# A change to a kernel

A Trainium2 kernel in Tile. Each change is traced through the code before it is run; then its result is given, and at the end why.

## The inputs

From the reference program:

~~~python
D_MODEL = 1024
BATCH = 1
SEQ = 256
DEPTH = 1
D_MIX = D_MODEL
D_CONV = D_MIX // 2
CONV_GROUPS = 8
D_GLA = D_MIX - D_CONV
GLA_HEADS = 4
HEAD_V = D_GLA // GLA_HEADS
HEAD_K = HEAD_V // 2
D_GLA_K = GLA_HEADS * HEAD_K
GATE_RANK = 16
GATE_NORMALIZER = 16.0
CHUNK = 64
D_FF = 2816
CONV_WIDTH = 3
EPS = 1e-6
SPLIT_SIZES = (D_CONV, D_CONV, D_CONV,
               D_GLA_K, D_GLA_K, D_GLA, D_GLA,
               GATE_RANK, GATE_RANK)
D_IN = sum(SPLIT_SIZES)
QBLK = 128
P_DIM = 256
MLA_HEADS = 8
Q_LORA = 256
KV_LORA = 128
NOPE_D = 64
ROPE_D = 32
V_D = 64
ROPE_THETA = 10000.0
ML_HEADS = 4
ML_HD = 128
ML_W = ML_HEADS * ML_HD
CONV_K = 4
MIX_W = MLA_HEADS * V_D + ML_W
IN_W = Q_LORA + KV_LORA + ROPE_D + ML_W + ML_W + ML_HEADS + ML_HEADS
N_GROUPS = 4
EXPERTS_PER_GROUP = 8
N_EXPERTS = N_GROUPS * EXPERTS_PER_GROUP
TOP_K = 2
D_EXPERT = 256
MOE_BLK = 128
_drawn_inputs = setup_inputs
def setup_inputs(seed=0):
    out = dict(first_inputs(seed))
    for name, value in second_inputs(seed + 1).items():
        if name != "x":
            out[name + "_2"] = value
    return out
def setup_inputs(seed=0):
    import zlib
    import numpy as np
    out = dict(_drawn_inputs(seed))
    spreads = {}
    factors = {'gate_bias_fwd': 2.871,
     'gate_bias_bwd': 2.804,
     'q_norm_g_2': 8.0,
     'kv_norm_g_2': 7.984,
     'conv_b_2': 3.882,
     'b_igate_2': 64.0,
     'mh_norm_g_2': 13.791,
     'ml_skip_2': 24.863,
     'b_router_group_2': 64.0,
     'b_router_expert_2': 42.057,
     'norm_ple_g_2': 64.0,
     'norm_ffn_g_2': 6.189}
    for name, (base, spread) in spreads.items():
        noise = np.random.default_rng([zlib.crc32(name.encode()), seed]).standard_normal(out[name].shape)
        drawn = base * np.exp(spread * noise) if base else spread * noise
        out[name] = jnp.asarray(drawn.astype(out[name].dtype))
    for name, factor in factors.items():
        out[name] = (out[name] * factor).astype(out[name].dtype)
    return out
~~~

## The kernel

This version passes the check below. Parts that the changes do not touch are left out, as marked.

~~~python
import math
from contextlib import ExitStack
import numpy as np
import concourse.bass as bass
import concourse.tile as tile
from concourse import mybir
FT = mybir.dt.float32
FR = mybir.dt.float32r
BF = mybir.dt.bfloat16
I32 = mybir.dt.int32
U32 = mybir.dt.uint32
AF = mybir.ActivationFunctionType
OP = mybir.AluOpType
AX = mybir.AxisListType
PSUM = bass.MemoryType.PSUM
T = 256
D = 1024
KT = 8
FF = 22
EPS = 1e-6
LAG = 2
COLS = {}
def _col_layout():
    at = 0
    for name, n in (("g_mix", 8), ("g_mix_post", 8), ("g_ffn", 8), ("g_ffn_post", 8), ("conv_a", 12),
                    ("gate_bias", 4), ("head_norm", 1), ("conv_ffn", 132), ("g_mix2", 8), ("g_q", 2),
                    ("g_kv", 1), ("conv_w", 16), ("conv_b", 4), ("mh_norm", 4), ("ml_skip", 4),
                    ("g_moe", 8), ("g_ple", 8), ("gate_if", 2), ("rope", 4), ("slot", 16)):
        COLS[name] = (at, n)
        at += n
    return at
NCOL = _col_layout()
class Act:
    SETS = {AF.Exp: "natural_log_exp_and_others", AF.Ln: "natural_log_exp_and_others", AF.Silu: "silu_and_others",
            AF.Tanh: "silu_and_others", AF.Sin: "silu_and_others"}
    def __init__(self, tc):
        self.tc, self.eng = tc, tc.nc.scalar
        self.dma_start = self.eng.dma_start
        self.now, self.users, self.load, self.block = None, [], None, None
    def order(self, later, earlier):
        self.tc.add_manual_dep(later, earlier.name, mybir.DependencyInfo(mybir.DependencyClass.NoSync,
                                                                         mybir.DependencyReason.DATA), reason="table set")
    def table(self, name):
        b = self.tc.nc.cur_bb
        if b is not self.block:
            self.block, self.users, self.load = b, [], None
        if name != self.now:
            ld = self.eng.preload_act_table_set(name).ins
            for u in self.users:
                self.order(ld, u)
            self.now, self.users, self.load = name, [], ld
    def activation(self, out, in_, func, **kw):
        name = self.SETS.get(func)
        if name:
            self.table(name)
        i = self.eng.activation(out, in_, func, **kw)
        if name:
            if self.load is not None:
                self.order(i.ins, self.load)
            self.users.append(i.ins)
        return i
class Kern:
    def __init__(self, ctx, tc, I, out, dump=None):
        self.ctx, self.tc, self.I, self.out, self.dump = ctx, tc, I, out, dump
        self.nc = tc.nc
        self.V, self.A, self.PE, self.SP, self.G = self.nc.vector, Act(tc), self.nc.tensor, self.nc.sync, self.nc.gpsimd
    def col(self, name, i=0, rows=slice(None)):
        at, n = COLS[name]
        return self.cols[rows, at + i:at + i + 1]
    def copy_r(self, out, in_, scale=1.0):
        self.A.activation(out, in_, AF.Copy, scale=scale)
    def split(self, hl, src, scale=None):
        if scale is None:
            self.A.activation(hl[:, 0], src, AF.Copy)
            self.V.tensor_tensor(hl[:, 1], src, hl[:, 0].bitcast(FT), op=OP.subtract)
        else:
            self.A.activation(hl[:, 0], src, AF.Copy, scale=scale)
            self.V.scalar_tensor_tensor(hl[:, 1], src, scale, hl[:, 0].bitcast(FT), op0=OP.mult, op1=OP.subtract)
    def mm3(self, ps, wH, wL, xH, xL, first, last):
        mm = self.PE.matmul
        mm(ps, wH, xH, start=first, stop=False, skip_group_check=True)
        mm(ps, wH, xL, start=False, stop=False, skip_group_check=True)
        mm(ps, wL, xH, start=False, stop=last, skip_group_check=True)
    def mm(self, ps, lhsT, rhs, first=True, last=True):
        self.PE.matmul(ps, lhsT, rhs, start=first, stop=last, skip_group_check=True)
    def rsqrt(self, out, src):
        self.A.activation(out, src, AF.Ln, bias=self.epsc[:, 0:1])
        self.A.activation(out, out, AF.Exp, scale=-0.5)
    def acc(self, name="acc"):
        return self.pp.tile([128, 512], FT, name=name, tag="acc", bufs=4)
    def bank(self, name="mm"):
        return self.pp.tile([128, 512], FT, name=name, tag="mm", bufs=4)
    def stream_init(self, raw, hl):
        self.raw_bufs, self.hl_bufs = raw, hl
        self.pages, self.where = [], []
        self.n_load = self.n_prep = self.n_take = 0
        self.raw_t, self.hl_t = {}, {}
    def stream_add(self, dram, n_units):
        for u in range(n_units):
            if u % 2 == 0:
                self.pages.append((dram[u // 2], min(2, n_units - u)))
            self.where.append((len(self.pages) - 1, u % 2))
    def _load(self):
        j = self.n_load
        if j < len(self.pages):
            src, n = self.pages[j]
            t = self.wring.tile([128, 2048], FT, name="raw", tag="raw", bufs=self.raw_bufs)
            self.SP.dma_start(t[:, 0:n * 1024], src[:, 0:n * 1024])
            self.raw_t[j] = t
            self.n_load += 1
    def _prep(self):
# ... lines 112 to 115 left out
        hl = self.wring.tile([128, 2, 1024], FR, name="hl", tag="hl", bufs=self.hl_bufs)
# ... lines 117 to 119 left out
        if i == self.pages[pg][1] - 1:
            del self.raw_t[pg]
            while self.n_load < min(len(self.pages), pg + 1 + self.raw_bufs):
                self._load()
    def take(self):
        u = self.n_take
        while self.n_prep <= u:
            self._prep()
        self.n_take += 1
        return self.hl_t.pop(u)
    def pump(self):
        while self.n_prep < min(self.n_take + self.hl_bufs - 1, len(self.where)):
            self._prep()
    def strips(self, extra=None, bank=None):
        bank = bank or self.bank
        ps = [bank(), bank()]
        for j in range(4):
            w = self.take().rearrange("p a (k n) -> p a k n", k=2)
            for k in range(2):
# ... lines 139 to 141 left out
                for s in range(4):
                    ms = slice(s * 128, (s + 1) * 128)
                    self.mm3(ps[s // 2][:, (s % 2) * T:(s % 2 + 1) * T], w[:, 0, k, ms], w[:, 1, k, ms],
                             self.xH[:, kt], self.xL[:, kt], kt == 0 and s % 2 == 0, kt == KT - 1)
            self.pump()
        return [p.rearrange("p (a t) -> p a t", a=2) for p in ps]
    def rows_product(self, acc, hls, acts, first, last):
        for b in range(4):
            for i, (hl, a) in enumerate(zip(hls, acts)):
                for s in range(2):
                    ms = slice((2 * b + s) * 128, (2 * b + s + 1) * 128)
                    self.mm3(acc[b][:, s * T:(s + 1) * T], hl[:, 0, ms], hl[:, 1, ms], a[:, 0], a[:, 1],
                             first and i == 0 and s == 0, last and i == len(hls) - 1)
    def run(self):
        tc, nc, ctx = self.tc, self.nc, self.ctx
        self.const = ctx.enter_context(tc.tile_pool(name="const", bufs=1))
        self.pp = ctx.enter_context(tc.tile_pool(name="psum", bufs=1, space=PSUM))
        self.wring_cm = tc.tile_pool(name="wring", bufs=1, side="right")
# ... lines 160 to 165 left out
        self.lp = ctx.enter_context(tc.tile_pool(name="long", bufs=1, reuse_waits="tile"))
        with tc.tile_pool(name="b1", bufs=1) as self.b1:
            bm_cm = tc.tile_pool(name="bm", bufs=1)
# ... lines 169 to 178 left out
    def consts(self):
        nc, V, A, G = self.nc, self.V, self.A, self.G
        c = self.const
        jp = self.bm.tile([128, 128], I32, name="jp")
        G.iota(jp, pattern=[[1, 128]], base=0, channel_multiplier=-1)
        self.ident = c.tile([128, 128], FT, name="ident")
        V.tensor_scalar(self.ident, jp, 0, None, op0=OP.is_equal)
        self.ident1 = self.bm.tile([128, 128], FT, name="ident1")
        V.tensor_scalar(self.ident1, self.ident, 1.0, None, op0=OP.add)
        self.upper = c.tile([128, 128], I32, name="upper")
        V.tensor_scalar(self.upper, jp, 0, None, op0=OP.is_gt)
        self.ones = c.tile([128, 128], FT, name="ones")
        G.memset(self.ones, 1.0)
        self.onesh = c.tile([128, 128], FT, name="onesh")
        G.memset(self.onesh, 1.0 / 128)
    def mixer(self, bm_cm):
        nc, V, A, G, PE, SP = self.nc, self.V, self.A, self.G, self.PE, self.SP
        I, b1, c, bm = self.I, self.b1, self.const, self.bm
        mm, mm3, col = self.mm, self.mm3, self.col
        self.cols = c.tile([128, NCOL], FT, name="cols")
        xT = self.xT = c.tile([128, KT, T], FT, name="xT", tag="c8")
        lr_raw = bm.tile([128, KT, 32], FT, name="lr_raw")
        gup = bm.tile([128, 512], FT, name="gup")
# ... lines 202 to 210 left out
        self.onesD = c.tile([128, 128], FT, name="onesD")
        G.memset(self.onesD, 1.0 / D)
        self.epsc = c.tile([128, 2], FT, name="epsc")
        G.memset(self.epsc[:, 0:1], EPS)
        G.memset(self.epsc[:, 1:2], 1.0)
        xHL = self.lp.tile([128, 2, KT, T], FR, name="xHL", tag="hlA")
        sq = b1.tile([128, KT, T], FT, name="sq", tag="w8", bufs=3)
        lrw = bm.tile([128, 2, KT, 32], FR, name="lrw")
# ... lines 219 to 231 left out
        rb = bm.tile([128, T], FT, name="rb")
        rb2 = bm.tile([128, T], FT, name="rb2")
        rb_b2 = rb[:, None, :].to_broadcast([128, 2, T])
        rb2_b2 = rb2[:, None, :].to_broadcast([128, 2, T])
        lrT = bm.tile([128, T], FT, name="lrT")
        V.memset(lrT, 0.0)
        p_lr = self.acc()
        def lr(kt):
            mm3(p_lr[0:32, 0:T], lrw[:, 0, kt], lrw[:, 1, kt], xH[:, kt], xL[:, kt], kt == 0, kt == KT - 1)
# ... lines 241 to 249 left out
        q = bm.tile([128, 2, T], FT, name="q")
        k = bm.tile([128, 2, T], FT, name="k")
# ... lines 252 to 254 left out
        mn = bm.tile([128, 4, T], FT, name="mn", tag="g4", bufs=6)
        e = bm.tile([128, 4, T], FT, name="e", tag="g4", bufs=6)
        cum = bm.tile([128, 4, 2, 128], FT, name="cum", tag="g4", bufs=6)
        cm = bm.tile([128, 4, 2, 128], FT, name="cm", tag="g4", bufs=6)
        ep = bm.tile([128, 4, T], FT, name="ep", tag="g4", bufs=6)
        en = bm.tile([128, 4, T], FT, name="en", tag="g4", bufs=6)
        fac = bm.tile([128, 4], FT, name="fac")
        qd = bm.tile([128, 2, 2, T], FT, name="qd", tag="m4", bufs=5)
        kd = bm.tile([128, 2, 2, T], FT, name="kd", tag="m4", bufs=5)
        for s in range(4):
            src = ppre[s // 2][:, (s % 2) * T:(s % 2 + 1) * T]
            A.activation(e[:, s], src, AF.Abs, bias=col("gate_bias", s))
            V.tensor_scalar(mn[:, s], src, col("gate_bias", s), 0.0, op0=OP.add, op1=OP.min)
        A.activation(e, e, AF.Exp, scale=-1.0)
        A.activation(e, e, AF.Ln, bias=self.epsc[:, 1:2])
# ... lines 270 to 301 left out
        rcol = bm.tile([128, 2], FT, name="rcol")
        v = bm.tile([128, 2, 512], FT, name="v", tag="m4", bufs=5)
# ... lines 304 to 307 left out
        at = bm.tile([128, 2, 2, 2, 128], FT, name="at")
# ... lines 309 to 320 left out
        ktok = bm.tile([128, 4, 128], FT, name="ktok")
# ... lines 322 to 328 left out
        sgo = bm.tile([128, 4, T], FT, name="sgo", tag="m4", bufs=5)
        for g, pg in enumerate(self.strips()):
            V.tensor_tensor(sgo[:, 2 * g:2 * g + 2], pg, rb_b2, op=OP.mult)
        st = bm.tile([128, 4, T], FT, name="st", tag="m4", bufs=5)
# ... lines 333 to 345 left out
        yHL = self.lp.tile([128, 2, KT, T], FR, name="yHL", tag="hlB")
        cvt = lambda n: bm.tile([128, 2, T], FT, name=n, tag="cv", bufs=5)
        def conv_out(i0, u, pb):
            a = cvt("ca")
            for i in range(2):
                A.activation(a[:, i], u[:, i], AF.Copy, scale=col("conv_a", 4 + i0 + i))
                V.scalar_tensor_tensor(a[:, i, 1:], u[:, i, :-1], col("conv_a", i0 + i), a[:, i, 1:], op0=OP.mult,
                                       op1=OP.add)
                V.scalar_tensor_tensor(a[:, i, :-1], u[:, i, 1:], col("conv_a", 8 + i0 + i), a[:, i, :-1], op0=OP.mult,
                                       op1=OP.add)
            V.tensor_tensor(a, a, rb_b2, op=OP.mult)
            V.tensor_tensor(a, pb, a, op=OP.mult)
            self.split(yHL[:, :, i0:i0 + 2], a)
# ... lines 359 to 364 left out
        osq = bm.tile([128, 4, T], FT, name="osq", tag="g4", bufs=6)
        ro = bm.tile([128, 4, T], FT, name="ro", tag="g4", bufs=6)
        ob = bm.tile([128, 4, T], FT, name="ob", tag="g4", bufs=6)
# ... lines 368 to 398 left out
        xHL = self.lp.tile([128, 2, KT, T], FR, name="xHL2", tag="hlA")
# ... lines 400 to 403 left out
    def boundary(self, acc, xT, g_post, g_next, xHL):
        V, A, b1, mm, col = self.V, self.A, self.b1, self.mm, self.col
        sq = b1.tile([128, KT, T], FT, name="sqy", tag="w8", bufs=3)
        y = b1.tile([128, KT, T], FT, name="yg", tag="w8", bufs=3)
# ... lines 408 to 415 left out
        r = b1.tile([128, T], FT, name="rp", tag="rp", bufs=2)
        self.rsqrt(r, ps[:, 0:T])
        rb = r[:, None].to_broadcast([128, 2, T])
        self.sq = b1.tile([128, KT, T], FT, name="sqx", tag="w8", bufs=3)
# ... lines 420 to 427 left out
    def norm_factor(self, out):
        ps = self.bank()
        for kt in range(KT):
            self.mm(ps[:, 0:T], self.onesD, self.sq[:, kt], kt == 0, kt == KT - 1)
        self.rsqrt(out, ps[:, 0:T])
    def feed_forward(self):
        V, A, b1, mm, col, tc = self.V, self.A, self.b1, self.mm, self.col, self.tc
        ff_cm = tc.tile_pool(name="ff", bufs=1, reuse_waits="tile")
        ff = ff_cm.__enter__()
        self.b2c_cm = tc.tile_pool(name="b2c", bufs=1, side="right", reuse_waits="tile")
        self.b2c = self.b2c_cm.__enter__()
        r2 = b1.tile([128, T], FT, name="rn", tag="rp", bufs=2)
        acc = [self.acc() for _ in range(4)]
        NG = FF // 2
        aHL = {}
        for n in range(NG + 1):
            if n < NG:
# ... lines 445 to 448 left out
                u = ff.tile([128, 4, T], FT, name="fu", tag="fu", bufs=2)
                w = ff.tile([128, 4, T], FT, name="fw", tag="fw", bufs=2)
# ... lines 451 to 463 left out
                aHL[n] = ff.tile([128, 2, 2, T], FR, name="aHL", tag="aHL", bufs=3)
                self.split(aHL[n], u[:, 2:4])
            if n:
                a = aHL.pop(n - 1)
                if n == NG:
                    self.rows_product(acc, [self.take(), self.take()], [a[:, :, 0], a[:, :, 1]], False, True)
                    self.pump()
                else:
                    for j in range(2):
                        self.rows_product(acc, [self.take()], [a[:, :, j]], n == 1 and j == 0, False)
                        self.pump()
            if n == 2:
# ... lines 476 to 478 left out
        self.r3 = self.b2c.tile([128, T], FT, name="r3")
        self.x2T = self.xT
        xHL = self.lp.tile([128, 2, KT, T], FR, name="x2HL", tag="hlA")
# ... lines 482 to 485 left out
    def bcast_rows(self, ap, n, rows=128):
        return bass.AP(tensor=ap.tensor, offset=ap.offset, ap=[[0, rows], [1, n]])
    def consts2(self, ff):
        V, A, G, SP, c, b2c, I, col = self.V, self.A, self.G, self.SP, self.const, self.b2c, self.I, self.col
        self.w_m = b2c.tile([128, 3, 4, 128], FT, name="w_m")
        SP.dma_start(self.w_m, I["w_m"])
        self.wr = c.tile([128, KT, 36], FT, name="wr")
        SP.dma_start(self.wr, I["w_r"])
        self.br = c.tile([128, 36], FT, name="br")
        SP.dma_start(self.br, self.bcast_rows(I["b_r"], 36))
        at = COLS["g_moe"][0]
        V.tensor_tensor(self.wr, self.wr, self.cols[:, at:at + KT, None].to_broadcast([128, KT, 36]), op=OP.mult)
        r = slice(64, 128)
        pi_ = ff.tile([128, T], I32, name="pos_i", tag="cv", bufs=3)
        G.dma_start(pi_[r], self.bcast_rows(I["pos"], T, 64))
        cs = self.cs = b2c.tile([128, T], FT, name="cs")
        G.memset(cs[0:64], 1.0)
        ang = ff.tile([128, T], FT, name="ang", tag="cv", bufs=3)
        kk = ff.tile([128, T], FT, name="kk", tag="cv", bufs=3)
# ... lines 505 to 509 left out
        for cc in (6.28125, 0.0019350051879882812, 3.0199159795074593e-07):
            V.scalar_tensor_tensor(ang[r], kk[r], -cc, ang[r], op0=OP.mult, op1=OP.add)
        V.tensor_scalar(ang[r], ang[r], col("rope", 2, r), 3.1415925, op0=OP.add, op1=OP.min)
        V.tensor_scalar(ang[r], ang[r], -3.1415925, None, op0=OP.max)
        A.activation(cs[r], ang[r], AF.Sin)
        V.tensor_scalar(cs[r], cs[r], col("rope", 3, r), None, op0=OP.mult)
        tri = self.tri = b2c.tile([128, 384], FT, name="tri")
# ... lines 517 to 520 left out
        sel = self.sel = b2c.tile([128, 4, 128], FT, name="sel")
# ... lines 522 to 524 left out
        rep = self.rep = b2c.tile([128, 64], FT, name="rep")
# ... lines 526 to 528 left out
        mrow = self.mrow = b2c.tile([128, 128], BF, name="mrow")
        mcol = self.mcol = b2c.tile([128, 2, 512], BF, name="mcol")
# ... lines 531 to 535 left out
        self.rows = b2c.tile([128, 3, T], FT, name="rows")
        G.memset(self.rows, 0.0)
    def block2(self):
        tc, nc, c = self.tc, self.nc, self.const
        V, A, G, PE, SP, I = self.V, self.A, self.G, self.PE, self.SP, self.I
        mm, mm3, col = self.mm, self.mm3, self.col
        lp = self.lp
        b2_cm = tc.tile_pool(name="b2", bufs=1, reuse_waits="tile")
# ... lines 544 to 547 left out
        rr = b2.tile([128, 2, T], FT, name="rr")
        cHL = b2.tile([128, 2, 3, T], FR, name="cHL")
        fz, iz, fe, bb, ur = [b2.tile([128, T], FT, name=n, tag="k1", bufs=5) for n in ("fz", "iz", "fe", "bb", "ur")]
        pHL = b2.tile([128, 2, 2, T], FR, name="pHL")
        xm = b2.tile([128, 4, T + 3], FT, name="xm")
        qT = b2.tile([128, 8, T], FT, name="qT")
        kT = b2.tile([128, 8, T], FT, name="kT")
        first_p = [b2.tile([128, 512], FT, name="p", tag="p", bufs=5)]
        first_pt = [b2.tile([128, 384], FT, name="pt", tag="pt", bufs=3)]
        va = b2.tile([128, 2, 512], FT, name="va")
        first_mx = [b2.tile([128, 2, 4], FT, name="mx", tag="mx", bufs=6)]
        pmi, pcq = self.strips()
        self.norm_factor(r3)
        cc = b2.tile([128, 3, T], FT, name="cc", tag="a4", bufs=2)
        csq = b2.tile([128, 3, T], FT, name="csq", tag="a4", bufs=2)
# ... lines 563 to 584 left out
        V.tensor_tensor(ur[64:128], ur[64:128], cs[64:128], op=OP.mult)
        V.tensor_scalar(fz[g], fz[g], col("gate_if", 1, g), 0.0, op0=OP.add, op1=OP.min)
        V.tensor_tensor_scan(out=bb[g], data0=fz[g], data1=fe[g], initial=0.0, op0=OP.add, op1=OP.subtract)
        V.scalar_tensor_tensor(rows[g, 0], iz[g], col("gate_if", 0, g), bb[g], op0=OP.add, op1=OP.subtract)
# ... lines 589 to 595 left out
        xc = b2.tile([128, 4, T], FT, name="xc")
        sz = b2.tile([128, 4, T], FT, name="sz")
# ... lines 598 to 635 left out
        yHL = lp.tile([128, 2, KT, T], FR, name="yHL2", tag="hlA")
        SC = 1.0 / math.sqrt(96)
        def soft(t, h0):
            n = 4 if t == 0 else 2
            ks = 128 * (t + 1)
            ps = self.bank()
# ... lines 642 to 645 left out
            mx = first_mx.pop() if first_mx else b2.tile([128, 2, 4], FT, name="mx", tag="mx", bufs=6)
            V.tensor_reduce(mx[:, 0, 0:n], pv, axis=AX.X, op=OP.max)
            V.tensor_scalar(mx[:, 0, 0:n], mx[:, 0, 0:n], -SC, None, op0=OP.mult)
            p = first_p.pop() if first_p else b2.tile([128, 512], FT, name="p", tag="p", bufs=5)
# ... lines 650 to 655 left out
        def attend(hp, p0, p1):
            po = self.acc()
            for s in range(2):
# ... lines 659 to 663 left out
                pt = first_pt.pop() if first_pt else b2.tile([128, 384], FT, name="pt", tag="pt", bufs=3)
                if s:
                    A.activation(pt, ps[:, 0:384], AF.Copy)
                else:
                    V.tensor_copy(pt, ps[:, 0:384])
                r = slice(64 * s, 64 * s + 64)
# ... lines 670 to 673 left out
        mq = b2.tile([128, 4, T], FT, name="mq", tag="a4", bufs=2)
        mk = b2.tile([128, 4, T], FT, name="mk", tag="a4", bufs=2)
        mv = b2.tile([128, 2, 4, 129], FT, name="mv")
        G.memset(mv[:, :, :, 128:129], 1.0)
        def ml_qk():
            for n, dst in ((0, mq), (1, mk)):
                for h in range(4):
                    if h % 2 == 0:
                        ps = self.bank()
                    mm(ps[:, (h % 2) * T:(h % 2 + 1) * T], w_m[:, n, h], xc[:, h])
                    if h % 2:
                        A.activation(dst[:, h - 1:h + 1], ps.rearrange("p (a t) -> p a t", a=2), AF.Copy)
            for h in range(4):
                V.tensor_scalar(xc[:, h], xc[:, h], col("ml_skip", h), None, op0=OP.mult)
        gc = b2.tile([128, 2, 2, 4], FT, name="gc")
        def ml_v():
            for t in range(2):
                ps = self.bank()
                for h in range(4):
                    mm(ps[:, h * 128:(h + 1) * 128], xm[:, h, 3 + t * 128:3 + (t + 1) * 128], w_m[:, 2, h])
                A.activation(mv[:, t, :, 0:128], ps.rearrange("p (h e) -> p h e", h=4), AF.Copy)
            pco = self.bank()
            for n, r in ((0, 0), (1, 2)):
                for t in range(2):
                    PE.transpose(pco[:, (2 * n + t) * 128:(2 * n + t + 1) * 128], rows[:, r, t * 128:(t + 1) * 128],
                                 self.ident)
            V.tensor_copy(gc.rearrange("p n t h -> p (n t) h"), pco.rearrange("p (a k) -> p a k", a=4)[:, :, 32:36])
        ams = {}
        def ml_scores(h):
# ... lines 703 to 707 left out
            w = b2.tile([128, 384], FT, name="mw", tag="mw", bufs=2)
# ... lines 709 to 712 left out
            am = ams[h] = b2.tile([128, 384], FT, name="am", tag="am", bufs=3)
            V.scalar_tensor_tensor(am, ps[:, 0:384], 128.0 ** -0.5, w, op0=OP.mult, op1=OP.mult)
        def ml_out(hp):
            pn = [self.bank(), self.bank()]
            dn = b2.tile([128, 4], FT, name="dn", tag="dn", bufs=2)
            st = b2.tile([128, 4, 6], FT, name="bst", tag="bst", bufs=2)
            mv_ = b2.tile([128, 4, 2], FT, name="bmv", tag="bmv", bufs=2)
            vr = b2.tile([128, 4], FT, name="vr", tag="vr", bufs=2)
            hn = b2.tile([128, 2, 2, 128], FT, name="hn", tag="hn", bufs=2)
            for t in range(2):
                for i in range(2):
                    h = 2 * hp + i
                    am = ams[h]
                    parts = [(am[:, 0:128], 0)] if t == 0 else [(am[:, 128:T], 0), (am[:, T:384], 1)]
                    for j, (a, s) in enumerate(parts):
                        mm(pn[t][:, i * 129:(i + 1) * 129], a, mv[:, s, h], j == 0, j == len(parts) - 1)
# ... lines 729 to 752 left out
            o = b2.tile([128, 2, T], FT, name="mo", tag="mo")
# ... lines 754 to 776 left out
        p3 = soft(0, 4)
        attend(1, p0, p2)
        p4, p5 = soft(1, 4), soft(1, 6)
        ml_v()
        ml_scores(0)
        attend(2, p3, p4)
        ml_scores(1)
        attend(3, p3, p5)
        ml_out(0)
        ml_scores(2)
        ml_scores(3)
        ml_out(1)
        b2_cm.__exit__(None, None, None)
        self.ring = self.ctx.enter_context(tc.tile_pool(name="ring", bufs=1, reuse_waits="tile"))
        self.load_pages(1 + self.NR)
        acc = [[self.acc() for n in range(2)] for t in range(2)]
        for t in range(2):
            for kt in range(KT):
                mm(acc[t][kt // 4][:, (kt % 4) * 128:(kt % 4 + 1) * 128], x2T[:, kt, t * 128:(t + 1) * 128], self.ident,
                   kt % 4 == 0, False)
        for kts in [(kt,) for kt in range(5)] + [(5, 6, 7)]:
            hls = [self.take() for _ in kts]
            for t in range(2):
                ts = slice(t * 128, (t + 1) * 128)
                for n in range(2):
                    ns = slice(n * 512, (n + 1) * 512)
                    for hl, kt in zip(hls, kts):
                        mm3(acc[t][n], yHL[:, 0, kt, ts], yHL[:, 1, kt, ts], hl[:, 0, ns], hl[:, 1, ns], False,
                            kt == KT - 1)
            self.pump()
        self.x3_ps = acc
        self.b2c_cm.__exit__(None, None, None)
        self.wring_cm.__exit__(None, None, None)
        if self.dump == "x3":
            x3 = c.tile([128, 2, D], FT, name="x3", tag="c8")
            for t in range(2):
                for n in range(2):
                    V.tensor_copy(x3[:, t, n * 512:(n + 1) * 512], acc[t][n])
            SP.dma_start(self.out, x3)
            return
        self.moe()
    NR, NX = 11, 4
    def page_init(self):
        self.n_page = 0
        self.page2 = self.lp.tile([128, 2, 2048], FT, name="pg2", tag="hlB")
        self.pl = self.page2[:, 0].rearrange("p (t n) -> p t n", t=2)
        self.pT = self.page2[:, 0, 1536:].rearrange("p (k t) -> p k t", k=2)
        self.SP.dma_start(self.pT, self.I["pT"])
        self.todo = [(2 * g + e, j) for g in range(16) for j in range(3) for e in range(2)]
        self.epages = {}
    def page(self, src, dt=FT):
        j = self.n_page % (2 + self.NR + self.NX)
        self.n_page += 1
        if j == 0:
            if dt != FT:
                return self.page(src, dt)
            t = self.page2[:, 1]
        elif j < 1 + self.NR:
            t = self.ring.tile([128, 2048], dt, name="pg", tag=f"pg{j}")
        elif j < 1 + self.NR + self.NX:
            t = self.mp.tile([128, 2048], dt, name="px", tag=f"px{j}")
        else:
            t = self.const.tile([128, 2048], dt, name="pc", tag="c8")
        if src is not None:
            self.SP.dma_start(t, src)
        return t
    def load_pages(self, n):
        while self.todo and self.n_page < n:
            e, j = self.todo.pop(0)
            self.epages[e, j] = self.page(self.I["we"][3 * e + j])
    def rsqrt_col(self, pool, out, x, n):
        V = self.V
        yi = pool.tile([128, n], I32, name="rs_i", tag="rs_i", bufs=2)
        t = pool.tile([128, n], FT, name="rs_t", tag="rs_t", bufs=2)
        V.tensor_scalar(yi, x.bitcast(I32), 1, None, op0=OP.logical_shift_right)
        V.tensor_scalar(yi, yi, -1, 0x5f3759df, op0=OP.mult, op1=OP.add)
        y = yi.bitcast(FT)
        for i in range(3):
            V.tensor_tensor(t, y, y, op=OP.mult)
            V.scalar_tensor_tensor(t, t, -0.5, x, op0=OP.mult, op1=OP.mult)
            V.scalar_tensor_tensor(out, t, 1.5, y, op0=OP.add, op1=OP.mult)
            y = out
    def moe(self):
        tc, nc, c, lp = self.tc, self.nc, self.const, self.lp
        V, A, G, PE, SP, I = self.V, self.A, self.G, self.PE, self.SP, self.I
        mm, mm3, col = self.mm, self.mm3, self.col
        ctx = self.ctx
        mp = self.mp = ctx.enter_context(tc.tile_pool(name="moe", bufs=1, side="right", reuse_waits="tile"))
        pages, load_pages = self.epages, self.load_pages
        load_pages(1 + self.NR + self.NX)
        ic = mp.tile([128, T], FT, name="ic")
        G.iota(ic.rearrange("p (e r) -> p e r", e=4), pattern=[[256, 4], [1, 64]], base=0, channel_multiplier=0,
               allow_small_or_imprecise_dtypes=True)
        ie = mp.tile([128, 32], FT, name="ie")
        G.iota(ie, pattern=[[256, 32]], base=0, channel_multiplier=0, allow_small_or_imprecise_dtypes=True)
        ig = mp.tile([128, 8], FT, name="ig")
        G.iota(ig, pattern=[[1024, 8]], base=0, channel_multiplier=0, allow_small_or_imprecise_dtypes=True)
        rev = mp.tile([128, 32], FT, name="rev")
        G.iota(rev, pattern=[[-1, 32]], base=32, channel_multiplier=0, allow_small_or_imprecise_dtypes=True)
        upb = mp.tile([128, 128], BF, name="upb")
        V.tensor_copy(upb, self.upper)
        onb = mp.tile([128, 128], BF, name="onb")
        V.memset(onb, 1.0)
        x3 = c.tile([128, 2, D], FT, name="x3", tag="c8")
        hr = lp.tile([128, 2, 2, D], FR, name="hr", tag="hlA")
        ss = mp.tile([128, 4], FT, name="ss")
        xt = mp.tile([128, 2, KT, 128], FT, name="x3T", tag="xg", bufs=2)
        lg = mp.tile([128, 2, 36], FT, name="lg")
        rt = [mp.tile([128, 10], FT, name="rt", tag=f"rt{t}") for t in range(2)]
        oh = mp.tile([128, 2, 2, 32], FT, name="oh")
        pk = mp.tile([128, 2, 32], BF, name="pk")
        r4 = mp.tile([128, 2], FT, name="r4")
        for t in range(2):
            for n in range(2):
# ... lines 891 to 893 left out
                sqj = mp.tile([128, 512], FT, name="sqj", tag="gh", bufs=2)
# ... lines 895 to 916 left out
        cw = mp.tile([128, 5, 2], FT, name="cw")
        rk = mp.tile([128, 2, 32], FT, name="rk")
        V.tensor_tensor(rk, prk[:, 0:64].rearrange("p (t e) -> p t e", t=2), ie[:, None].to_broadcast([128, 2, 32]),
                        op=OP.add)
        jo = mp.tile([128, 2, 2, 32], FT, name="jo")
# ... lines 922 to 935 left out
        mxi = mp.tile([128, 1], I32, name="mxi")
        V.tensor_reduce(rt[0][:, 0:1], pmx[:, 0:32], axis=AX.X, op=OP.max)
        V.tensor_copy(mxi, rt[0][:, 0:1])
        cg = mp.tile([128, 2, 2, 8], FT, name="cg")
        load_pages(2 + self.NR + self.NX)
        identR = c.tile([128, 128], FR, name="identR", tag="upper")
        V.tensor_copy(identR, self.ident)
# ... lines 943 to 945 left out
        def gather_prep(b):
            gh = mp.tile([128, 2, T], FR, name="gh", tag="gh", bufs=2)
            for t in range(2):
                c0, c1 = (cg[:, n, t, b:b + 1] if b else cw[:, n, t:t + 1] for n in range(2))
                V.tensor_scalar(gh[:, t], ic, c0, None, op0=OP.is_equal)
                V.scalar_tensor_tensor(gh[:, t], ic, c1, gh[:, t].bitcast(FT), op0=OP.is_equal, op1=OP.add)
            xgs[b] = (gh, mp.tile([128, KT, T], FT, name="xg", tag="xg", bufs=2))
        def gather(b, k2):
            gh, xg = xgs[b]
            ps = self.bank()
            for k in range(2):
                kt = 2 * k2 + k
                ks = slice(kt * 128, (kt + 1) * 128)
                for t in range(2):
                    for s in range(2):
                        mm(ps[:, k * T:(k + 1) * T], hr[:, s, t, ks], gh[:, t], t + s == 0, t + s == 2)
                if k:
                    A.activation(xg[:, kt], ps[:, k * T:(k + 1) * T], AF.Copy, scale=col("g_moe", kt))
                else:
                    V.tensor_scalar(xg[:, kt], ps[:, k * T:(k + 1) * T], col("g_moe", kt), None, op0=OP.mult)
        def scatter_prep(g):
            gt = mp.tile([128, T], FR, name="gt", tag="gt", bufs=2)
            ws = mp.tile([128, 4], FT, name="wsl", tag="wsl", bufs=3)
            pid = col("slot", g)
            V.tensor_scalar(gt, rowb[:, 0], pid, None, op0=OP.is_equal)
            V.scalar_tensor_tensor(gt, rowb[:, 1], pid, gt.bitcast(FT), op0=OP.is_equal, op1=OP.add)
            jk = mp.tile([128, T], FT, name="jk", tag="jkk")
            for n in range(2):
                V.scalar_tensor_tensor(jk, rowb[:, n], pid, rowb[:, 2 + n], op0=OP.is_equal, op1=OP.mult,
                                       accum_out=ws[:, n:n + 1])
            V.tensor_tensor(ws[:, 2:3], ws[:, 0:1], ws[:, 1:2], op=OP.add)
            V.scalar_tensor_tensor(jk, gt.bitcast(FT), 1.0, rowb[:, 4], op0=OP.mult, op1=OP.mult, accum_out=ws[:, 3:4])
            gts[g] = (gt, ws[:, 2:3], ws[:, 3:4])
        ys = {}
        def up(g):
            xg = xgs[g // 2][1]
            ps = self.bank()
            for kt in range(KT):
                for e in range(2):
                    w = pages[2 * g + e, kt // 4].rearrange("p (k n) -> p k n", k=4)
                    s0 = (g % 2) * 128 + 64 * e
                    mm(ps[64 * e:64 * e + 64], xg[:, kt, s0:s0 + 64], w[:, kt % 4], kt == 0, kt == KT - 1)
            return ps
        def glu(g, ps):
            a = mp.tile([128, T], FT, name="ea", tag="ea")
            A.activation(a, ps[:, 0:T], AF.Silu, scale=gts[g][2])
            V.scalar_tensor_tensor(a, ps[:, T:2 * T], gts[g][2], a, op0=OP.mult, op1=OP.mult)
            return a
        def act_t(a):
            ps = self.bank()
            for f in range(2):
                PE.transpose(ps[:, f * 128:(f + 1) * 128], a[:, f * 128:(f + 1) * 128], self.ident)
            at = mp.tile([128, 2, 128], FT, name="eat", tag="eat")
            V.tensor_copy(at, ps[:, 0:T].rearrange("p (f s) -> p f s", f=2))
            return at
        def down(g, at):
            gt, ws = gts[g][:2]
            yh = mp.tile([128, 2, D], FR, name="yh", tag="yh", bufs=1)
            for n in range(2):
                ps = self.bank()
                ns = slice(n * 512, (n + 1) * 512)
                for f in range(2):
                    for e in range(2):
                        w = pages[2 * g + e, 2].rearrange("p (f n) -> p f n", f=2)
                        mm(ps[64 * e:64 * e + 64], at[:, f, 64 * e:64 * e + 64], w[:, f, ns], f == 0, f == 1)
                A.activation(yh[:, 0, ns], ps, AF.Copy, scale=ws)
                V.scalar_tensor_tensor(yh[:, 1, ns], ps, ws, yh[:, 0, ns].bitcast(FT), op0=OP.mult, op1=OP.subtract)
            ys[g] = yh
        def scatter(g):
            gt, yh = gts.pop(g)[0], ys.pop(g)
            for t in range(2):
                for n in range(2):
                    for s in range(2):
                        mm(acc[t][n], gt[:, t * 128:(t + 1) * 128], yh[:, s, n * 512:(n + 1) * 512], False,
                           g == 15 and s == 1)
        gather_prep(0)
        for k2 in range(4):
            gather(0, k2)
        V.tensor_tensor(cg, cw[:, 0:2, :, None].to_broadcast([128, 2, 2, 8]),
                        ig[:, None, None].to_broadcast([128, 2, 2, 8]), op=OP.subtract)
        pu = up(0)
        rowb = mp.tile([128, 5, T], FT, name="rowb", tag="rowb")
        dg = mp.tile([128, 2, 5, 128], FT, name="dg", tag="yh")
        pr = [self.bank(), self.bank()]
        for t in range(2):
            V.tensor_tensor(dg[:, t], self.ident[:, None].to_broadcast([128, 5, 128]),
                            cw[:, :, t, None].to_broadcast([128, 5, 128]), op=OP.mult)
            mm(pr[0], self.ones, dg[:, t, 0:4].rearrange("p n k -> p (n k)"))
            A.activation(rowb[:, 0:4, t * 128:(t + 1) * 128], pr[0].rearrange("p (n k) -> p n k", n=4), AF.Copy)
            if t == 0:
                pr[0] = self.bank()
            mm(pr[1][:, t * 128:(t + 1) * 128], self.ones, dg[:, t, 4])
        A.activation(rowb[:, 4], pr[1][:, 0:T], AF.Copy)
        for t in range(2):
            for n in range(2):
                for s in range(2):
                    mm(acc[t][n], identR, hr[:, s, t, n * 512:(n + 1) * 512], s == 0, False)
        scatter_prep(0)
        for g in range(16):
            b = g // 2 + 1
            if g % 2 == 0 and b < 8:
                gather_prep(b)
            a = glu(g, up(g) if g else pu)
            if g and g != 12:
                scatter(g - 1)
            if b < 8:
                gather(b, 2 * (g % 2))
            at = act_t(a)
            if b < 8:
                gather(b, 2 * (g % 2) + 1)
            down(g, at)
            if g == 11:
                scatter(11)
                self.overflow(acc, hr, cw, rowb, mxi)
            if g < 15:
                scatter_prep(g + 1)
            load_pages(6 * g + 6 + 2 + self.NR + self.NX + (3 if g >= 11 else 0))
        wpg = [self.page(I["wpg"][j]) for j in range(4)]
        scatter(15)
        self.tail(acc, wpg)
    def route(self, t, lg, rt, oh, pk, rev):
        V, mp = self.V, self.mp
        gl = lg[:, 32:36]
        eq = mp.tile([128, 36], FT, name="eq", tag="eq", bufs=2)
        lm = mp.tile([128, 32], FT, name="lm", tag="lm", bufs=2)
        V.tensor_reduce(rt[:, 0:1], gl, axis=AX.X, op=OP.max)
        V.scalar_tensor_tensor(eq[:, 32:36], gl, rt[:, 0:1], rev[:, 0:4], op0=OP.is_equal, op1=OP.mult)
        V.tensor_reduce(rt[:, 9:10], eq[:, 32:36], axis=AX.X, op=OP.max)
        V.tensor_scalar(eq[:, 32:36], eq[:, 32:36], rt[:, 9:10], 1.0, op0=OP.is_equal, op1=OP.subtract)
        V.scalar_tensor_tensor(lm.rearrange("p (g e) -> p g e", g=4), eq[:, 32:36, None].to_broadcast([128, 4, 8]), 1e30,
                               lg[:, 0:32].rearrange("p (g e) -> p g e", g=4), op0=OP.mult, op1=OP.add)
        for n in range(2):
            m = rt[:, 1 + n:2 + n]
            V.tensor_reduce(m, lm, axis=AX.X, op=OP.max)
            V.scalar_tensor_tensor(eq[:, 0:32], lm, m, rev, op0=OP.is_equal, op1=OP.mult)
            V.tensor_reduce(rt[:, 9:10], eq[:, 0:32], axis=AX.X, op=OP.max)
            V.tensor_scalar(oh[:, n], eq[:, 0:32], rt[:, 9:10], None, op0=OP.is_equal)
            if n == 0:
                V.scalar_tensor_tensor(lm, oh[:, 0], -3e30, lm, op0=OP.mult, op1=OP.add)
        V.tensor_tensor(pk, oh[:, 0], oh[:, 1], op=OP.add)
        V.tensor_tensor(rt[:, 3:4], rt[:, 2:3], rt[:, 1:2], op=OP.subtract)
        V.tensor_scalar(rt[:, 4:8], gl, rt[:, 0:1], None, op0=OP.subtract)
    def overflow(self, acc, hr, cw, rowb, mxi):
        tc, nc, mp = self.tc, self.nc, self.mp
        V, A, G, PE, SP, I = self.V, self.A, self.G, self.PE, self.SP, self.I
        mm, col = self.mm, self.col
        NS = 96
        most = nc.values_load(mxi[0:1, 0:1], min_val=0, max_val=T)
        pg = [self.page(None) for _ in range(3)]
        with tc.If(most > 64):
            ids = self.const.tile([128, 2 * NS + 2], FT, name="ids", tag="wr")
            G.iota(ids[:, 0:2 * NS], pattern=[[1, 2 * NS]], base=64, channel_multiplier=0,
                   allow_small_or_imprecise_dtypes=True)
            G.iota(ids[:, 2 * NS:], pattern=[[NS, 2]], base=64, channel_multiplier=1, allow_small_or_imprecise_dtypes=True)
            with tc.For_i(0, 32, 1) as e:
                for j in range(3):
                    SP.dma_start(pg[j], I["we"][bass.ds(e * 3 + j, 1)].rearrange("o p n -> p (o n)"))
                gh = mp.tile([128, 2, 2 * NS], FR, name="gho", tag="gh", bufs=2)
                for t in range(2):
                    V.tensor_scalar(gh[:, t], ids[:, 0:2 * NS], cw[:, 0, t:t + 1], None, op0=OP.is_equal)
                    V.scalar_tensor_tensor(gh[:, t], ids[:, 0:2 * NS], cw[:, 1, t:t + 1], gh[:, t].bitcast(FT),
                                           op0=OP.is_equal, op1=OP.add)
                xg = mp.tile([128, KT, 2 * NS], FT, name="xgo", tag="xg", bufs=2)
                for kt in range(KT):
                    ps = self.bank()
# ... lines 1111 to 1115 left out
                for q in range(2):
# ... lines 1117 to 1120 left out
                    gt = mp.tile([128, T], FR, name="gto", tag="gt", bufs=2)
                    jk = mp.tile([128, T], FT, name="jko", tag="jkk")
                    ws = mp.tile([128, 4], FT, name="wso", tag="wsl", bufs=3)
# ... lines 1124 to 1132 left out
                    a = mp.tile([128, T], FT, name="eao", tag="ea")
# ... lines 1134 to 1138 left out
                    at = mp.tile([128, 2, NS], FT, name="eato", tag="eat")
                    V.tensor_copy(at, pt[:, 0:2 * NS].rearrange("p (f s) -> p f s", f=2))
                    yh = mp.tile([128, 2, D], FR, name="yho", tag="yh", bufs=1)
# ... lines 1142 to 1156 left out
    def tail(self, acc, wpg):
        lp, mp = self.lp, self.mp
        V, A, PE, SP, I = self.V, self.A, self.PE, self.SP, self.I
        gf = mp.tile([128, D], FT, name="gf", tag="xg", bufs=2)
        SP.dma_start(gf, self.bcast_rows(I["g_final"], D))
        hls = []
        for kt in range(KT):
            hl = self.page(None, FR).rearrange("p (a n) -> p a n", a=2)
            self.split(hl, wpg[kt // 2][:, (kt % 2) * 1024:(kt % 2 + 1) * 1024], self.col("g_ple", kt))
            hls.append(hl)
        x4 = self.page(None).rearrange("p (t n) -> p t n", t=2)
        if self.dump == "x4":
            for t in range(2):
                for n in range(2):
                    V.tensor_copy(x4[:, t, n * 512:(n + 1) * 512], acc[t][n])
            SP.dma_start(self.out, x4)
            return
        xHL = lp.tile([128, 2, 2, KT * 128], FR, name="x4HL", tag="hlA")
        sqj = mp.tile([128, 512], FT, name="sqk", tag="gh", bufs=2)
        ss = mp.tile([128, 4], FT, name="ss5")
        r5 = mp.tile([128, 2], FT, name="r5")
        for t in range(2):
            for n in range(2):
                ns = slice(n * 512, (n + 1) * 512)
                V.tensor_copy(x4[:, t, ns], acc[t][n])
                A.activation(sqj, acc[t][n], AF.Square, accum_out=ss[:, 2 * t + n:2 * t + n + 1])
                ps = self.bank()
                for k in range(4):
                    kt = 4 * n + k
                    PE.transpose(ps[:, k * 128:(k + 1) * 128], x4[:, t, kt * 128:(kt + 1) * 128], self.ident)
                self.split(xHL[:, :, t, ns], ps)
            s1 = ss[:, 2 * t:2 * t + 1]
            V.tensor_tensor(s1, s1, ss[:, 2 * t + 1:2 * t + 2], op=OP.add)
            V.tensor_scalar(s1, s1, 4.0 / D, 4 * EPS, op0=OP.mult, op1=OP.add)
            self.rsqrt_col(mp, r5[:, t:t + 1], s1, 1)
        out = mp.tile([128, 2, D], FT, name="fo", tag="yh")
        s6 = mp.tile([128, 4], FT, name="s6")
        r6 = mp.tile([128, 2], FT, name="r6")
        for t in range(2):
            for n in range(2):
                ns = slice(n * 512, (n + 1) * 512)
                ps = self.bank()
                for kt in range(KT):
                    ks = slice(kt * 128, (kt + 1) * 128)
                    self.mm3(ps, xHL[:, 0, t, ks], xHL[:, 1, t, ks], hls[kt][:, 0, ns], hls[kt][:, 1, ns], kt == 0,
                             kt == KT - 1)
                th = mp.tile([128, 512], FT, name="th", tag="gh", bufs=2)
                A.activation(th, ps, AF.Tanh, scale=r5[:, t:t + 1])
                V.scalar_tensor_tensor(th, th, 1.0, self.pl[:, t, ns], op0=OP.add, op1=OP.mult)
                V.tensor_tensor(x4[:, t, ns], x4[:, t, ns], th, op=OP.add)
                A.activation(th, x4[:, t, ns], AF.Square, accum_out=s6[:, 2 * t + n:2 * t + n + 1])
            s1 = s6[:, 2 * t:2 * t + 1]
            V.tensor_tensor(s1, s1, s6[:, 2 * t + 1:2 * t + 2], op=OP.add)
            V.tensor_scalar(s1, s1, 1.0 / D, EPS, op0=OP.mult, op1=OP.add)
            self.rsqrt_col(mp, r6[:, t:t + 1], s1, 1)
            for n in range(2):
                ns = slice(n * 512, (n + 1) * 512)
                V.scalar_tensor_tensor(out[:, t, ns], x4[:, t, ns], r6[:, t:t + 1], gf[:, ns], op0=OP.mult, op1=OP.mult)
                SP.dma_start(self.out[:, t, ns], out[:, t, ns])
def _strip(w, cols):
    k = w.shape[0] // 128
    return w[:, cols].reshape(k, 128, -1).transpose(1, 0, 2)
def _unit(a):
    return np.ascontiguousarray(a).reshape(128, 1024)
def _pages(units):
    assert len(units) % 2 == 0
    u = np.stack(units).reshape(len(units) // 2, 2, 128, 1024).transpose(0, 2, 1, 3)
    return np.ascontiguousarray(u).reshape(len(units) // 2, 128, 2048)
def layout(x):
    f = np.float32
    g = {k: np.asarray(v) for k, v in x.items()}
    A = {}
    A["xT"] = np.ascontiguousarray(g["x"][0].T.reshape(8, 128, T).transpose(1, 0, 2))
    cols = np.zeros((128, NCOL), f)
    def put(name, a):
        at, n = COLS[name]
        a = np.asarray(a, f)
        cols[:a.shape[1], at:at + n] = a.reshape(n, -1).T
# ... lines 1235 to 1251 left out
    at = COLS["gate_if"][0]
    cols[32:36, at] = g["b_igate_2"][0]
    cols[32:36, at + 1] = g["b_fgate_2"][0]
    at = COLS["rope"][0]
    inv = (f(1) / np.power(f(10000.0), np.arange(0, 32, 2, dtype=f) / f(32))).astype(f)
    cols[64:128, at] = np.tile(inv, 4)
# ... lines 1258 to 1262 left out
    at = COLS["slot"][0]
# ... lines 1264 to 1269 left out
    A["w_lr"] = np.ascontiguousarray(_strip(w_in, ar(3072, 3104)))
    up = np.zeros((32, 512), f)
    up[0:16, 0:256] = g["gate_up_fwd"][0]
    up[16:32, 256:512] = g["gate_up_bwd"][0]
    A["gate_up"] = up
    units = []
    def four(w, starts):
        c4 = _strip(w, np.concatenate([ar(at, at + 128) for at in starts]))
        units.extend(_unit(c4[:, 2 * j:2 * j + 2]) for j in range(4))
# ... lines 1279 to 1332 left out
def kernel(**inputs):
# ... lines 1334 to 1337 left out
    aps = {k: nc.dram_tensor("in_" + k, a.shape, mybir.dt.from_np(a.dtype), kind="ExternalInput").ap()
           for k, a in arrays.items()}
    out = nc.dram_tensor("out", (128, 2, D), FT, kind="ExternalOutput").ap()
# ... lines 1341 to 1347 left out
~~~

## The check

Each version is built for the chip and then run in the instruction-level simulator with its race detector on. The run must end, and the outputs must be finite and agree with the reference within bounds. A version can fail by a data race, a semaphore race, a deadlock, NaN or inf, wrong values, a read of memory that it has not written, or a refusal by the build. The simulator fills memory that was never written with NaN and refuses most reads of bytes that still belong to an earlier tile. Tile gives a tile its slot at its first write; tiles of one tag take their slots in the order in which the code first writes them, while other ready work may be reordered; a deadlock over slots is found when the kernel is built.

## Change 1, to the kernel above

~~~diff
--- before.py
+++ after.py
@@ -822,7 +822,11 @@
         self.pl = self.page2[:, 0].rearrange("p (t n) -> p t n", t=2)
         self.pT = self.page2[:, 0, 1536:].rearrange("p (k t) -> p k t", k=2)
         self.SP.dma_start(self.pT, self.I["pT"])
-        self.todo = [(2 * g + e, j) for g in range(16) for j in range(3) for e in range(2)]
+        self.todo = []
+        for g in range(17):
+            a = [(2 * g + e, j) for j in range(2) for e in range(2) if g < 16]
+            b = [(2 * g - 2 + e, 2) for e in range(2) if g]
+            self.todo += b + a if g == 12 else a + b
         self.epages = {}
     def page(self, src, dt=FT):
         j = self.n_page % (2 + self.NR + self.NX)
@@ -1045,21 +1049,26 @@
             b = g // 2 + 1
             if g % 2 == 0 and b < 8:
                 gather_prep(b)
-            a = glu(g, up(g) if g else pu)
+            a = glu(g, pu)
             if g and g != 12:
                 scatter(g - 1)
             if b < 8:
                 gather(b, 2 * (g % 2))
-            at = act_t(a)
-            if b < 8:
                 gather(b, 2 * (g % 2) + 1)
+            if g:
+                at = act_t(a)
+            if g < 15 and g != 11:
+                pu = up(g + 1)
+            if g == 0:
+                at = act_t(a)
             down(g, at)
             if g == 11:
                 scatter(11)
                 self.overflow(acc, hr, cw, rowb, mxi)
+                pu = up(12)
             if g < 15:
                 scatter_prep(g + 1)
-            load_pages(6 * g + 6 + 2 + self.NR + self.NX + (3 if g >= 11 else 0))
+            load_pages(min(96, 6 * g + 10) + 2 + self.NR + self.NX + (3 if g >= 11 else 0))
         wpg = [self.page(I["wpg"][j]) for j in range(4)]
         scatter(15)
         self.tail(acc, wpg)
~~~

### Trace

1. The diff, hunk by hunk.
 - `page_init`: `self.todo` is reordered. Each trip g adds a (four up pages of group g) and b (two down pages of group g-1); at g == 12, b goes before a. Touches `epages`, tags `pg1`..`pg11`, `px12`..`px15`, `c8` and `page2[:, 1]`.
 - Loop, `glu(g, pu)`: the up product now comes from a PSUM bank (tag `mm`, bufs 4) filled one trip earlier.
 - Both gathers come before `act_t`; `up(g + 1)` follows `act_t`, except at g = 0, where it precedes it.
 - g == 11: `up(12)` is traced after `self.overflow(...)`.
 - `load_pages` bound: from `6 * g + 6` to `min(96, 6 * g + 10)`, still plus 17, and plus 3 from g = 11.

2. Page order. Trip 0 gives up 0 at positions 0..3. Trip k ≥ 1 starts at 6k-2: up k at 6k-2..6k+1, down k-1 at 6k+2 and 6k+3. Trip 12 starts at 70 and is swapped: down 11 at 70, 71; up 12 at 72..75. Trip 13 gives up 13 at 76..79 and down 12 at 80, 81. Trip 16 has only down 15, at 94, 95. The total is 96, every pair once.

3. Slots. `page` uses `j = self.n_page % (2 + self.NR + self.NX)`, which is modulo 17: 0 is `page2[:, 1]`, 1..11 are ring tags, 12..15 are `px`, 16 is `c8`. Each tag has one buffer from a pool with `bufs=1`. Page n therefore takes the place of page n-17.

4. Does the new load bound overwrite pages still to be read? At the end of trip 0 the traced readers are up(0), up(1) and down(0): positions 0..9, so 10 pages. The bound is 10 + 17 = 27, so the last index is 26, replacing 9. At g = 5: up(6) is at 34..37 and down(5) at 38, 39; 40 pages are consumed, the bound is 57, and the last page replaces 39. At g = 10: up(11) at 64..67 and down(10) at 68, 69; 70 are consumed, the bound is 87, and page 86 replaces 69. The load is exact each time, with nothing in reserve. Slot 0, a rewritten view with no tag of its own (pages 17, 34, 51, 68, 85), is also rewritten only after its readers are traced. The ordinary loads are sound.

5. Trip 11 in detail. On entry `n_page` is 87. The trip runs `glu(11, pu)`, `scatter(10)`, the gathers and `act_t`. `if g < 15 and g != 11` skips the early up. `down(11)` reads positions 70 and 71. Then `scatter(11)` and `self.overflow(...)` run, and only after that `pu = up(12)`.

6. `overflow` takes `pg = [self.page(None) for _ in range(3)]`: indices 87, 88, 89, slots 2, 3, 4, tags `pg2`, `pg3`, `pg4`. They displace positions 70, 71 and 72. Are all three finished? 70 and 71 are down 11, whose last reader is `down(11)`, already traced. Position 72 is the first of up 12, that is `epages[24, 0]`, and 72 % 17 = 4, so it holds `pg4`. Its readers are the matmuls of `up(12)` with `w = pages[2 * g + e, kt // 4]` for e = 0 and kt 0..3, all traced after `overflow`.

7. Is the earlier version's count different? There, `n_page` on entry to trip 11 was 66 + 17 = 83; overflow took 83..85 and displaced 66..68, all group 11 pages, and `up(11)` and `down(11)` had read every page of that group. Three slots were free. The new order frees only two, since up 11 was consumed and replaced a trip earlier.

8. What the third tile then needs. `page(None)` makes the tile without writing it; its first write is `SP.dma_start(pg[j], ...)` with j = 2, inside `tc.If(most > 64)` and `tc.For_i(0, 32, 1)`. The slot is granted at that write and needs the release of page 72's tile, which depends on all its accessors, `up(12)` included. So the conditional's DMA waits for `up(12)`.

9. Could `up(12)` be scheduled ahead of the conditional, as ready work? The If block is scheduled as a unit, so `up(12)` cannot enter it. Hoisting it before the block meets a second obstacle: `up` begins with `ps = self.bank()`, tag `mm`, and the overflow body also does `ps = self.bank()` for each kt. Tiles of one tag are first written in code order, so the overflow banks come before the bank of `up(12)`. The body's DMA needs page 72 released; the release needs `up(12)`; `up(12)` needs its `mm` turn after the body's banks. This is a cycle over slots. Whether `most > 64` holds at run time does not matter, because slots are given while building.

10. Other places. `up(g + 1)` for odd g needs `xgs[(g + 1) // 2]` complete: at g = 1, b = 1, k2 = 2 and 3 precede `up(2)`, and k2 = 0 and 1 ran at g = 0. Tag `xg` with two buffers: `xgs[2]` at g = 2 replaces `xgs[0]`, whose readers up(0) and up(1) are traced by the end of g = 0. `xgo` in overflow replaces `xgs[5]`, last read by up(11) in trip 10. These close.

11. `mm` banks per ordinary trip in code order: gather, gather, act_t, next `pu`, down, down; the next trip's `glu` reads `pu` before any later gather has need of its slot, and nothing `glu` waits for sits behind a bank of its own trip: `gts` of g + 1 is prepared by `scatter_prep` before it. At g = 15 no up is made. `ea` and `eat` each have their reader traced before the next tile. Matmul operands, shapes and partition starts (0 and 64) in `up` are unchanged.

12. The body of `overflow` is partly left out; the printed lines suffice for the tile creation, the DMA into all three `pg[j]`, and the bank allocation. `tail` needs nothing settled, since the failure precedes it.

13. Weighing: there is one fault, certain on every schedule. Overflow needs three free page slots where the new order leaves two, so `pg4` is asked for inside the conditional while `up(12)` after it still has to read it. Had the page been an untagged view, wrong weights would be the result whenever `most > 64` holds at run time; with a tagged tile the write has to wait. The forecast is a deadlock over slots, found when the kernel is built.

Verdict before the run: it deadlocks (chance of passing: 4 in 100).

### Result

The version deadlocked.

~~~text
DeadlockException: Deadlock detected!
Tile pg_6016 (needed by I-6017, BassTileConditionalBlock from kernel.py::1104) is waiting for a slot of tag 'pg4' of pool 'ring' (bufs=1); all of that tag's slots are held by pg_5746.
Tile pg_6207 (needed by I-6208, InstDMACopy from kernel.py::845) is waiting for a slot of tag 'pg5' of pool 'ring' (bufs=1); all of that tag's slots are held by pg_5748.
Tile pg_6209 (needed by I-6210, InstDMACopy from kernel.py::845) is waiting for a slot of tag 'pg6' of pool 'ring' (bufs=1); all of that tag's slots are held by pg_5750.
Tile pg_6211 (needed by I-6212, InstDMACopy from kernel.py::845) is waiting for a slot of tag 'pg7' of pool 'ring' (bufs=1); all of that tag's slots are held by pg_5831.
Tile pg_6213 (needed by I-6214, InstDMACopy from kernel.py::845) is waiting for a slot of tag 'pg8' of pool 'ring' (bufs=1); all of that tag's slots are held by pg_5833.
Tile pg_6215 (needed by I-6216, InstDMACopy from kernel.py::845) is waiting for a slot of tag 'pg9' of pool 'ring' (bufs=1); all of that tag's slots are held by pg_5835.
Tile pg_6217 (needed by I-6218, InstDMACopy from kernel.py::845) is waiting for a slot of tag 'pg10' of pool 'ring' (bufs=1); all of that tag's slots are held by pg_5837.
Tile pg_6296 (needed by I-6297, InstDMACopy from kernel.py::845) is waiting for a slot of tag 'pg11' of pool 'ring' (bufs=1); all of that tag's slots are held by pg_5839.
Tile px_6298 (needed by I-6299, InstDMACopy from kernel.py::845) is waiting for a slot of tag 'px12' of pool 'moe' (bufs=1); all of that tag's slots are held by px_5841.
Tile px_6300 (needed by I-6301, InstDMACopy from kernel.py::845) is waiting for a slot of tag 'px13' of pool 'moe' (bufs=1); all of that tag's slots are held by px_5928.
Tile px_6469 (needed by I-6470, InstDMACopy from kernel.py::845) is waiting for a slot of tag 'px14' of pool 'moe' (bufs=1); all of that tag's slots are held by px_5930.
[cut]
~~~

## Trying a fix

Steps 6 to 9 found it: `pg_6016`, wanted by the conditional at line 1104 on `pg4`, is page 89; its holder `pg_5746` is page 72. Loading one page fewer in trip 10 leaves `overflow` pages 86 to 88, which displace 69 to 71. The message is cut.

~~~diff
--- before.py
+++ after.py
@@ -1069,5 +1069,5 @@
             if g < 15:
                 scatter_prep(g + 1)
-            load_pages(min(96, 6 * g + 10) + 2 + self.NR + self.NX + (3 if g >= 11 else 0))
+            load_pages(min(96, 6 * g + 10) + 2 + self.NR + self.NX + (3 if g >= 11 else 0) - (g == 10))
         wpg = [self.page(I["wpg"][j]) for j in range(4)]
         scatter(15)
~~~

Overflow then uses `pg1` to `pg3`, whose readers, `down(10)` and `down(11)`, precede it. Position 86, first read by `down(13)`, becomes page 89 after `up(12)`. The total stays 99. Trip 11 still loads to page 95, displacing 76 to 78 before `up(13)` is traced; those tagged loads can wait, as similar ones did before the change. The untagged slot, page 85, is next rewritten by page 102. A hidden fault in left-out overflow lines is the remaining risk. Chance of passing: 88 in 100.

The patched version passed the check.

The run confirms that the build now orders the overflow block and that the outputs agree with the reference; the patched version was not run on a chip. It does not separate the change's hunks from one another. The patch cures the fault for the check: a third page with all its reads behind it exists before `overflow`. It gives up one page of prefetch, which moves from trip 10 to trip 11, after the block.

## Why change 1 failed

The deciding rule is the check's: a tile takes its slot at its first write, and tiles of one tag are first written in code order. The block is scheduled as a unit, so a reader traced after it could free the slot only by running before the whole block. The old kernel was safe because `up(11)` and `down(11)` had both read group 11 before `overflow`.

On a chip. The build stops while the instructions are being ordered, so no program exists and nothing reaches a chip.

The trace in hindsight. The forecast of a deadlock was right, by the right cause. Step 6 decided it, matching page 72 to `pg4`.

Two sentences are false. Step 7: "Three slots were free." In the earlier order group 11 filled 66 to 71 and all six had been read before `overflow`, so six were free; three were needed.

Step 4: "The load is exact each time" holds only to trip 10. At g = 11 the bound is 76 + 17 + 3 = 96, whose last page, 95, displaces 78, read by `up(13)` only later; a tagged load may wait for that, and the patched version keeps this bound.

The `mm` argument of step 9 is inference from printed lines; the message, as far as it is printed, does not name it. The patched version's pass bears out the conclusions of steps 10 and 11.

To carry over. When a change alters the order or the depth of the loads into a ring of one-buffer tags, recount at every place that takes extra pages, here `overflow`, how many displaced pages have had their last read traced before it; a reader traced after a conditional block cannot be counted on to free a slot that the block needs.
